# A change to a kernel

A Trainium2 kernel in raw Bass. Each change is traced through the code before it is run; then its result is given, and at the end why.

## The inputs

From the reference program:

~~~python
D_MODEL = 1024
BATCH = 1
SEQ = 512
DEPTH = 1
DEC_BATCH = 8
DEC_SEQ = 4
PAST_LEN = 4096
PAGE_SIZE = 128
N_META = 16
MIX_WIDTH = D_MODEL
GDN_WIDTH = MIX_WIDTH // 2
CONF_WIDTH = MIX_WIDTH - GDN_WIDTH
GDN_HEAD_DIM = 128
GDN_HEADS = GDN_WIDTH // GDN_HEAD_DIM
GDN_CONV = 4
GDN_CHUNK = 64
QKV_WIDTH = 3 * GDN_WIDTH
CONF_CONV = 31
IN_WIDTH = QKV_WIDTH + GDN_WIDTH + 2 * GDN_HEADS + 2 * CONF_WIDTH
N_KEYS = 128
N_EXPERTS = N_KEYS * N_KEYS
PEER_HEADS = 8
PEER_KEY_DIM = 128
PEER_TOPK = 16
PEER_BLOCK = 128
DT_MIN = 0.001
DT_MAX = 0.1
EPS = 1e-6
kernel_name = 'gdn_conformer_peer_hybrid_step'
_drawn_inputs = setup_inputs
def setup_inputs(seed: int = 0) -> dict:
    key = jax.random.key(seed)
    ks = jax.random.split(key, 24)
    f32 = jnp.float32
    def nrm(k, shape, scale):
        return scale * jax.random.normal(k, shape, f32)
    dt = jnp.exp(jax.random.uniform(ks[7], (DEPTH, GDN_HEADS), f32, math.log(DT_MIN), math.log(DT_MAX)))
    return {
        'x_prompt': nrm(ks[0], (BATCH, SEQ, D_MODEL), 1.0),
        'x_sample': nrm(ks[1], (DEC_BATCH, DEC_SEQ, D_MODEL), 1.0),
        'state_gdn': nrm(ks[2], (DEPTH, DEC_BATCH, GDN_HEADS, GDN_HEAD_DIM, GDN_HEAD_DIM), 0.05),
        'state_qkv_conv': nrm(ks[3], (DEPTH, DEC_BATCH, GDN_CONV - 1, QKV_WIDTH), 1.0),
        'state_conf_conv': nrm(ks[4], (DEPTH, DEC_BATCH, CONF_CONV - 1, CONF_WIDTH), 1.0),
        'meta_tokens': nrm(ks[5], (N_META, D_MODEL), 1.0),
        'norm_mix_w': 1.0 + nrm(ks[6], (DEPTH, D_MODEL), 0.02),
        'w_in': nrm(ks[8], (DEPTH, D_MODEL, IN_WIDTH), D_MODEL ** -0.5),
        'conv_qkv_w': nrm(ks[9], (DEPTH, GDN_CONV, QKV_WIDTH), GDN_CONV ** -0.5),
        'a_log': jnp.log(jax.random.uniform(ks[10], (DEPTH, GDN_HEADS), f32, 1.0, 16.0)),
        'dt_bias': dt + jnp.log(-jnp.expm1(-dt)),
        'gdn_norm_w': 1.0 + nrm(ks[11], (DEPTH, GDN_HEAD_DIM), 0.02),
        'conf_dw_w': nrm(ks[12], (DEPTH, CONF_CONV, CONF_WIDTH), CONF_CONV ** -0.5),
        'conf_dw_b': nrm(ks[13], (DEPTH, CONF_WIDTH), 0.02),
        'conf_ln_w': 1.0 + nrm(ks[14], (DEPTH, CONF_WIDTH), 0.02),
        'conf_ln_b': nrm(ks[15], (DEPTH, CONF_WIDTH), 0.02),
        'w_out': nrm(ks[16], (DEPTH, MIX_WIDTH, D_MODEL), MIX_WIDTH ** -0.5),
        'norm_ffn_w': 1.0 + nrm(ks[17], (DEPTH, D_MODEL), 0.02),
        'w_query': nrm(ks[18], (DEPTH, D_MODEL, PEER_HEADS * 2 * PEER_KEY_DIM), D_MODEL ** -0.5),
        'sub_keys': nrm(ks[19], (DEPTH, PEER_HEADS, 2, N_KEYS, PEER_KEY_DIM), PEER_KEY_DIM ** -0.5),
        'expert_u': nrm(ks[20], (DEPTH, N_EXPERTS, D_MODEL), D_MODEL ** -0.5),
        'expert_v': nrm(ks[21], (DEPTH, N_EXPERTS, D_MODEL), PEER_HEADS ** -0.5),
        'final_norm_w': 1.0 + nrm(ks[22], (D_MODEL,), 0.02),
    }
def setup_inputs(seed=0):
    import zlib
    import numpy as np
    out = dict(_drawn_inputs(seed))
    spreads = {}
    factors = {'gdn_norm_w': 36.311,
     'conf_ln_w': 29.482,
     'conf_ln_b': 30.477,
     'final_norm_w': 22.467,
     'norm_ffn_w': 16.386}
    for name, (base, spread) in spreads.items():
        noise = np.random.default_rng([zlib.crc32(name.encode()), seed]).standard_normal(out[name].shape)
        drawn = base * np.exp(spread * noise) if base else spread * noise
        out[name] = jnp.asarray(drawn.astype(out[name].dtype))
    for name, factor in factors.items():
        out[name] = (out[name] * factor).astype(out[name].dtype)
    return out
~~~

## The kernel

This version passes the check below. Parts that the changes do not touch are left out, as marked.

~~~python
from contextlib import ExitStack
import numpy as np
import concourse.bass as bass
from concourse import mybir
F32 = mybir.dt.float32
F32R = mybir.dt.float32r
U32 = mybir.dt.uint32
BF16 = mybir.dt.bfloat16
ALU = mybir.AluOpType
ACT = mybir.ActivationFunctionType
AX = mybir.AxisListType
P = 128
D = 1024
KT = D // P
META, SEQ, NSEQ, STEPS = 16, 512, 8, 4
TP = META + SEQ
TS = NSEQ * STEPS
NT = TP + TS
TB = 112
NTB = NT // TB
HALF = NT // 2
HEADS, DH = 4, 128
QC, CC = 4, 31
QKV, GW, CW = 1536, 512, 512
NQ, NG = QKV // P, CW // P
INW = QKV + GW + 2 * HEADS + 2 * CW
QEXT = (QC - 1) + TP
QSEG = (QC - 1) + STEPS
CEXT = (CC - 1) + TP
CSEG = (CC - 1) + STEPS
PH, KD, NK, TOPK = 8, 128, 128, 16
# ... lines 32 to 82 left out
class Steps:
    def __init__(self, sem, counts):
        self.sem, self.counts, self.n = sem, counts, 0
    def op(self, ins, *name):
        ins.then_inc(self.sem, 1)
        self.n += 1
        if name:
            self.counts[name] = self.n
        return ins
    def now(self, eng):
        if self.n:
            eng.wait_ge(self.sem, self.n)
    def wait(self, eng, *name):
        eng.wait_ge(self.sem, self.counts.get(name, 1))
def linear_blocks():
    z0, ab0 = QKV, QKV + GW
    v0 = ab0 + 2 * HEADS
    blocks = [("ab", 0, [("in", ab0, P)])]
    blocks += [("qkv", i, [("in", WB * i, WB)]) for i in range(QKV // WB)]
    glu = [("glu", c, [("in", v0 + P * c, P), ("in", v0 + CW + P * c, P)]) for c in range(NG)]
    z = [("z", i, [("in", z0 + WB * i, WB)]) for i in range(GW // WB)]
    blocks[1:1] = [glu[0]]
    blocks += [glu[1], z[0], z[1], glu[3], glu[2]]
    blocks += [("out", i, [("out", WB * i, WB)]) for i in range(D // WB)]
    blocks += [("query", i, [("query", WB * i, WB)]) for i in range(2 * PH * KD // WB)]
# ... lines 108 to 113 stand in the diff
def build(nc, ins, outs, counts):
    (x_prompt, x_sample, state_gdn, state_qkv, state_conf, meta, norm_mix_w, w_in, conv_qkv_w, a_log,
     dt_bias, gdn_norm_w, conf_dw_w, conf_dw_b, conf_ln_w, conf_ln_b, w_out, norm_ffn_w, w_query,
     sub_keys, expert_uT, expert_u, expert_v, final_norm_w) = ins
# ... lines 118 to 125 left out
    with ctx:
        def at(name, shape, dt, word):
            return nc.alloc_sbuf_tensor_at(name, shape, dt, offset=base + 4 * word)
# ... lines 129 to 131 left out
        def place(name, shape, dt=F32, region="all"):
            words = int(np.prod(shape[1:])) * mybir.dt.size(dt) // 4
            words = -(-words // 8) * 8
            t = at(name, shape, dt, used[region])
            used[region] += words
            assert used[region] <= room
            return t
# ... lines 139 to 148 left out
        seq_of = place("seq_of", [TS, NSEQ])
        ones = place("ones", [P, P])
        iota = place("iota", [P, P])
        cols = place("cols", [P, 61])
        dwcols = place("dwcols", [P, CC * NG])
# ... lines 154 to 156 left out
        xT = place("xT", [P, 2, KT, NT], F32R)
# ... lines 158 to 168 left out
        qext = place("qext", [P, 2, QEXT + NSEQ * QSEG], region="m")
        w_g = used["m"]
        used["m"] += -(-(CEXT + NSEQ * CSEG) // 8) * 8
        gext = [at(f"gext{i}", [P, CEXT + NSEQ * CSEG], F32, w)
                for i, w in enumerate((w_g, w_wrow, raws + 3 * KT * WB, raws + 3 * KT * WB + D))]
        gate = place("gate", [P, NT], region="m")
        qkvT = place("qkvT", [P, NQ, NT], region="m")
        cT = place("cT", [P, NG, NT], region="m")
        abT = at("abT", [2 * HEADS, NT], F32, used["m"] - NT)
        zT = place("zT", [P, HEADS, NT], region="m")
# ... lines 179 to 185 stand in the diff
        WQ = place("WQ", [P, HEADS, NSEQ, 2 * STEPS], region="m")
        gls = place("gls", [P, NSEQ, HEADS], region="m")
        gm = place("gm", [TS, NSEQ, HEADS], region="m")
        gdn0 = used["m"]
        used["c"] = gdn0
        crow = place("crow", [61, P], region="c")
        dwrow = place("dwrow", [CC * NG, P], region="c")
        sconf = place("sconf", [120, 2, CW], region="c")
        sqkv = place("sqkv", [NSEQ * (QC - 1), QKV], region="c")
        scT = place("scT", [P, NG, NSEQ * (CC - 1)], region="c")
        used["d"] = gdn0
        used["d1"] = w_xT
        def delta_set(i, region):
            B = {}
            for name, shape in (("KH", [P, HEADS, DH]), ("KHT", [P, HEADS, P]), ("KE", [P, HEADS, DH]),
                                ("RA", [P, HEADS, 2, DH]), ("RB", [P, HEADS, 2, DH])):
                B[name] = place(f"{name}_{i}", shape, region=region)
            B["M"] = [place(f"M{m}_{i}", [P, HEADS, P], region=region) for m in range(8)]
# ... lines 204 to 207 left out
        assert used["d1"] <= w_xT + 2 * KT * NT
# ... lines 209 to 231 left out
        eqx = at("eqx", [P, 2 * PH, 2 * NT], BF16, w_xT)
# ... lines 233 to 242 left out
        SS = [at(f"SS{i}", [P, NSEQ, DH], F32, raws + KT * WB + 1024 * i) for i in range(HEADS)]
        CN = at("CN", [TB, 2, CW], F32, raws + 3 * KT * WB)
        lnst = at("lnst", [TB, NTB, 6 + 2 + 2], F32, late + 1088)
        sqb = [at(f"sqb{i}", [P, NT], F32, m0 + 512 + 1024 * i) for i in range(2)]
        RA2 = at("RA2", [P, 3 * CW], F32, raws)
        KTM = at("KTM", [TS, NSEQ * DH], F32, gdn0 + 512 * 3)
        ONB = [at(f"ONB{i}", [P, HEADS, DH], F32, raws + 3 * KT * WB + D + 512 * i) for i in range(2)]
        RA3 = at("RA3", [CC - 1 + TS, CW], F32, late + 1176 + 832)
# ... lines 251 to 275 left out
        V = Steps(sem("vector_done"), counts.setdefault("V", {}))
        A = Steps(sem("scalar_done"), counts.setdefault("A", {}))
        T = Steps(sem("tensor_done"), counts.setdefault("T", {}))
        G = Steps(sem("gpsimd_done"), counts.setdefault("G", {}))
# ... lines 280 to 303 left out
        nb = len(BLOCKS)
        first = {k: next(b for b in range(nb) if BLOCKS[b][0] == k) for k in ("ab", "out", "query")}
        raw_count = []
        for b in range(nb):
            raw_count.append(len(BLOCKS[b][2]) + (raw_count[b - 4] if b >= 4 else 0))
# ... lines 309 to 329 left out
        for n, _ in groups(0) + groups(SAMPLE):
# ... lines 331 to 340 left out
        def turn(n, ci):
            if ci >= LN:
                return LN_AT[n][0] + LN_AT[n][1] * (ci - LN), ci
            if n in ON_STEP:
                return ON_FIRST[ci] + ON_STEP[n], ci
# ... lines 346 to 361 stand in the diff
                pass
        GROUPS = sorted([(n, ci, e) for ci in range(LN) for n, e in groups(ci) if n != "sw"]
                        + [(n, LN + t, e) for t in range(NTB) for n, e in (("cs", V), ("cn", V), ("ln", A))],
                        key=lambda x: turn(x[0], x[1]))
        RING = [4, 5, 6, 7, 0, 1, 2]
        WHERE = {(n, ci): i for i, (n, ci, _) in enumerate(GROUPS)}
# ... lines 368 to 390 left out
        def unit_read(eng, u):
            b = max(b for b in range(nb) if UNIT0[b] <= u)
            (V if BLOCKS[b][0] == "out" else A).wait(eng, "unit", u)
        def rows(i, c, ci, width):
            return tok[0:c, i, ci, :].unsqueeze(2).to_broadcast([c, HEADS, width])
        def ostore(ci):
            if ci < 4:
                return qkvT[:, 2 * HEADS:3 * HEADS, CHUNKS[ci][0]:CHUNKS[ci][0] + P]
            return OS[0:CHUNKS[ci][1], ci - 4]
        SC_AB, SC_CUM, SC_QK = 2, 5, first["out"] - HEADS
        assert SET[SAMPLE] == 0
        for i in range(2):
            of_set = [ci for ci in FIRST if SET[ci] == i]
            for a, b in zip(of_set, of_set[1:]):
                assert turn("o1" if a == SAMPLE else "su", a)[0] < FIRST[b]
# ... lines 406 to 415 stand in the diff
            def load_rows(dst, s):
                sp.dma_start(dst[0:META, 0, :], meta).then_inc(s[0], 16)
                for t in range(NTB):
                    lo, hi = max(t * TB - META, 0), min((t + 1) * TB - META, SEQ)
                    r0 = META if t == 0 else 0
                    sp.dma_start(dst[r0:r0 + hi - lo, t, :], x_prompt[0, lo:hi, :]).then_inc(s[t], 16)
                sp.dma_start(dst[TB - TS:TB, NTB - 1, :], x_sample.rearrange("b s d -> (b s) d")
                             ).then_inc(s[NTB - 1], 16)
            def load_rows2(dst, s):
                sp.dma_start(dst[:, 0, :], x_prompt[0, 0:TSP, :]).then_inc(s, 16)
                sp.dma_start(dst[0:DB, 1:ND, :],
                             x_prompt[0, TSP:TSP + (ND - 1) * DB, :].rearrange("(t p) d -> p t d", p=DB)
                             ).then_inc(s, 16)
                sp.dma_start(dst[0:LASTP, ND, :], x_prompt[0, SEQ - LASTP:SEQ, :]).then_inc(s, 16)
                sp.dma_start(dst[LASTP:DB, ND, :], x_sample.rearrange("b s d -> (b s) d")).then_inc(s, 16)
# ... lines 431 to 434 left out
            def mixer_io():
                sp.dma_start(conf_sample[0][:, 0:CC - 1 - STEPS, :], state_conf[0][:, STEPS:CC - 1, :]
                             ).then_inc(out_done, 16)
                for hh in range(HEADS):
                    V.wait(sp, "low", first["out"] + hh // 2)
# ... lines 440 to 442 left out
                sp.dma_start(qkv_prompt[0, 0], RA2[0:QC - 1, 0:QKV]).then_inc(out_done, 16)
                for s in range(1, STEPS):
                    sp.dma_start(qkv_sample[0][:, s - 1, :],
                                 RA2[QC - 1 + s:QC - 1 + s + STEPS * (NSEQ - 1) + 1:STEPS, 0:QKV]
                                 ).then_inc(out_done, 16)
                sp.dma_start(conf_prompt[0, 0], RA3[0:CC - 1, :]).then_inc(out_done, 16)
                sp.dma_start(conf_sample[0][:, CC - 1 - STEPS:, :], RA3[CC - 1:, :]).then_inc(out_done, 16)
                V.wait(sp, "su", SAMPLE - 1)
                sp.dma_start(gdn_prompt[0, 0].rearrange("h k v -> k h v"), state[:]).then_inc(out_done, 16)
                sp.wait_ge(out_done, 16 * 8)
# ... lines 453 to 459 stand in the diff
                    load_rows2(h, h_in)
                    load_row(norm_ffn_w, row_in[1])
                if b == first["out"] + 3:
                    sp.dma_start(keysrow[:], sub_keys[0].rearrange("h p k d -> k (h p) d")).then_inc(keys_in, 16)
                if b in (first["out"] + 4, first["out"] + 5):
                    for hh in (2 * (b - first["out"] - 4), 2 * (b - first["out"] - 4) + 1):
# ... lines 466 to 468 left out
                    sp.wait_ge(ss_out, 32 * (b - first["out"] - 3))
                if b >= 4:
                    V.wait(sp, "low", b - 4)
                at_ = 0
                for name, c0, n in BLOCKS[b][2]:
# ... lines 474 to 476 left out
                if b == first["query"] + 5:
# ... lines 478 to 482 left out
            def load_pair(m):
                slot = (m + 1) % 4
                if m < 4:
                    V.wait(sp, "low", nb - 1 - (nb - 1 - slot) % 4)
# ... lines 487 to 490 left out
                if m < NK // 2:
                    src = expert_uT[2 * m:2 * m + 2].rearrange("k p t e -> p k (t e)")
                else:
                    src = Vw[:, 2 * m - NK:2 * m - NK + 2, :]
                sp.dma_start(RAWP[:, slot], src).then_inc(pair_in[slot], 16)
# ... lines 496 to 560 left out
        def _(pool):
            n = 0
            for dst, src in (
# ... lines 564 to 573 left out
                pool.dma_start(dst, src).then_inc(small_in, 16)
                n += 1
            assert n == 10
            def op(ins, *name):
                G.op(ins, *name)
                G.now(pool)
# ... lines 580 to 600 left out
            within(same_s[:], STEPS, 0.0, True)
            op(pool.memset(seq_of[:], 1.0))
            within(seq_of[:], STEPS, 0.0, False)
            op(pool.tensor_copy(tri_s[:], tri[0:TS, 0:TS]))
            within(tri_s[:], STEPS, 0.0, True)
            op(pool.tensor_copy(neg_s[:], neg[0:TS, 0:TS]))
            within(neg_s[:], STEPS, -BIG, True)
            op(pool.tensor_copy(pos_s[:], pos[0:TS, 0:TS]))
            within(pos_s[:], STEPS, BIG, True)
            op(pool.iota(iota[:], pattern=[[1, P]], base=0, channel_multiplier=0,
                         allow_small_or_imprecise_dtypes=True), "masks")
            T.wait(pool, "xT", 1, NTB - 1, 1)
            V.wait(pool, "xn", 1, NTB - 1)
            op(pool.memset(qext[:, :, 0:QC - 1], 0.0))
            op(pool.memset(gext[0][:, 0:CC - 1], 0.0))
# ... lines 616 to 641 stand in the diff
                    in_offset=bass.IndirectOffsetOnAxis(ap=idx[:, s_ % PAIRS:s_ % PAIRS + 1], axis=0)
                ).then_inc(rowg_in[s_ % 4], 16)
            for n in range(NK):
                pool.wait_ge(u_high, n + 1)
# ... lines 646 to 648 left out
                for s_ in GATHER_AT.get(n, ()):
# ... lines 650 to 661 left out
        def _(pe):
            mm = pe.matmul
            G.wait(pe, "ident")
            def constants():
                pe.wait_ge(small_in, 160)
                pe.transpose(bank[4][:, 0:61], crow[:], ident[0:61, 0:61])
                T.op(pe.transpose(bank[4][:, 128:128 + CC * NG], dwrow[:], ident[0:CC * NG, 0:CC * NG]), "cols")
                for c in range(NQ):
                    last = pe.transpose(bank[5][:, 24 * c:24 * c + 24], sqkv[:, P * c:P * c + P], ident[0:24, 0:24])
                T.op(last, "sqT")
                for c in range(NG):
# ... lines 673 to 675 left out
                T.op(last, "scT")
# ... lines 677 to 687 left out
            def linear(b, between=lambda n: None):
                kind, _, parts = BLOCKS[b]
                V.wait(pe, "low", b)
# ... lines 691 to 709 left out
            def scalars(b):
                if b == SC_AB:
                    unit_read(pe, UNIT0[first["ab"] + 1] - 1)
                    V.wait(pe, "scT")
# ... lines 714 to 744 left out
            V.wait(pe, "ab")
# ... lines 746 to 763 left out
            def tile(ci):
# ... lines 765 to 849 left out
                if s_:
                    for hh in range(HEADS):
# ... lines 852 to 855 left out
                        for q in range(NSEQ):
# ... lines 857 to 866 left out
                else:
# ... lines 868 to 873 left out
                    each("qs", lambda b2, i, hh: mm(b2[0:c, i * P:(i + 1) * P], qkvT[:, hh, c0:c0 + c],
# ... lines 875 to 884 left out
                                                          ident[0:c, 0:c]), c, (V, "onb"))
            def ln_tile(ci):
                t = ci - LN
                if ci == ROOTS:
# ... lines 889 to 897 stand in the diff
                                            ident[:])
                    T.op(last, n, ci)
                yield "ln"
                V.wait(pe, "cn", ci)
                free_bank("ln", ci)
                for c in range(NG):
# ... lines 904 to 906 left out
            side_by_side(tile, ln_tile)
            T.counts["mixer", "last"] = T.n
# ... lines 909 to 922 left out
            for b in range(first["out"], first["query"] - 1):
                linear(b)
                sample_state(b - first["out"] + 1)
            def last_out(n):
# ... lines 927 to 933 left out
                for t in {2: (0,), 3: (1,), 4: (2, 3, 4)}.get(n, ()):
# ... lines 935 to 937 left out
            linear(first["query"] - 1, last_out)
            unit_read(pe, UNIT0[first["query"]] - 1)
            V.wait(pe, "xlow", 2, NTP - 1, 1)
            def score(ct):
                unit_read(pe, UNIT0[first["query"]] + 2 * ct + 1)
# ... lines 943 to 948 left out
            for b in range(first["query"], nb):
                linear(b)
                i = b - first["query"]
# ... lines 952 to 1018 left out
        def _(act):
            def fn(out, in_, f, *name, **kw):
                return A.op(act.activation(out, in_, f, **kw), *name)
# ... lines 1022 to 1027 left out
            def square(k, t):
# ... lines 1029 to 1035 left out
                A.now(act)
# ... lines 1037 to 1040 left out
            def xhigh(k, t):
                c0, n = tile_rows(k, t)
                for i in range(2):
                    T.wait(act, "xT", k, t, i)
                    fn(xT[:, 0, 4 * i:4 * i + 4, c0:c0 + n],
                       norm_bank(k, t, i)[:, 0:4 * n].rearrange("p (k n) -> p k n", k=4), ACT.Copy,
                       "xhigh", k, t, i)
            def seqs(ap):
                return ap.rearrange("p (q s) -> p q s", q=NSEQ)
            def evacuate(b):
                kind, i, _ = BLOCKS[b]
                for u in range(UNIT0[b], UNIT0[b + 1]):
# ... lines 1053 to 1055 left out
                    src = bk[:, 0:HALF]
                    cols_ = slice(half * HALF, (half + 1) * HALF)
                    T.wait(act, "unit", u)
                    if kind == "ab":
                        fn(abT[:, cols_], bk[0:2 * HEADS, 0:HALF], ACT.Copy, "unit", u)
                    elif kind == "z":
                        fn(zT[:, 2 * i + m, cols_], src, ACT.Silu, "unit", u)
                    elif kind == "query":
# ... lines 1064 to 1066 left out
                        fn(qT[:, ct % 2, half * PHALF:(half + 1) * PHALF], bk[:, 0:PHALF], ACT.Copy, "unit", u)
                    elif kind == "qkv":
                        c = 2 * i + m
                        e = c % 2
                        if half == 0:
                            if c >= 2:
                                V.wait(act, "qconv", c - 2)
                            fn(qext[:, e, QC - 1:QC - 1 + HALF], src, ACT.Copy, "unit", u)
                        else:
                            k = TP - HALF
                            x = seqs(qext[:, e, QEXT:])
                            fn(qext[:, e, QC - 1 + HALF:QEXT], bk[:, 0:k], ACT.Copy)
                            fn(x[:, :, QC - 1:], seqs(bk[:, k:HALF]), ACT.Copy)
                            if c == 0:
                                V.wait(act, "sqT")
                            fn(x[:, :, 0:QC - 1], seqs(sqT[:, c, :]), ACT.Copy)
                            fn(qtail[:, c, :], bk[:, k - (QC - 1):HALF], ACT.Copy, "unit", u)
                    elif kind == "glu":
                        if n == 0 and i == 1:
                            V.wait(act, "xn", 1, NTB - 1)
                        if n == 0 and i >= 2:
                            V.wait(act, "low", first["out"] - 2)
                        k = TP - HALF
                        if n == 0:
                            fn(gext[i][:, CC - 1:CC - 1 + HALF], src, ACT.Copy, "unit", u)
                        elif n == 1:
                            x = seqs(gext[i][:, CEXT:])
                            fn(gext[i][:, CC - 1 + HALF:CEXT], bk[:, 0:k], ACT.Copy)
# ... lines 1095 to 1101 stand in the diff
                            fn(gate[:, cols_], src, ACT.Sigmoid, "unit", u)
            def silu(c):
                V.wait(act, "qconv", c)
                fn(qkvT[:, c, :], qkvT[:, c, :], ACT.Silu, "silu", c)
# ... lines 1106 to 1122 left out
            G.wait(act, "zeros")
            def scalars(b):
                if b == SC_AB:
                    V.wait(act, "ab")
                    fn(tok[:, X2], tok[:, BETA], ACT.Exp, scale=-1.0)
                    fn(tok[:, X3], tok[:, GD], ACT.Abs)
                    A.now(act)
# ... lines 1130 to 1140 left out
                if b >= SC_QK - 1 and b < SC_QK - 1 + HEADS:
                    for c in (2 * (b - SC_QK + 1), 2 * (b - SC_QK + 1) + 1):
                        if c >= 2:
                            T.wait(act, "qk2", c - 2)
                        A.now(act)
                        fn(sqb[c % 2][:], qkvT[:, c, :], ACT.Square, "qk2", c)
            done = 0
            for b in range(first["out"]):
                evacuate(b)
                while done < 2 * sum(x[0] == "qkv" for x in BLOCKS[:b]):
# ... lines 1151 to 1155 left out
            A.counts["qtail",] = A.n
# ... lines 1157 to 1160 left out
            V.wait(act, "low", first["out"] - 1)
# ... lines 1162 to 1211 left out
            def ln_tile(ci):
# ... lines 1213 to 1253 left out
            def hi_u(n):
# ... lines 1255 to 1257 left out
                act.activation(ws(n)[:, 0], raw(n), ACT.Copy).then_inc(u_high, 1)
            def hi_v(e):
# ... lines 1260 to 1265 left out
                act.activation(ws(n)[:, 0], raw(n), ACT.Copy).then_inc(v_high, 1)
# ... lines 1267 to 1308 left out
            for e in range(NK):
# ... lines 1310 to 1314 left out
                act.activation(AR[:, e % 4, 0, :], act2[:, e // 2 % 3, e % 2, :], ACT.Copy).then_inc(a_high, 1)
# ... lines 1316 to 1335 left out
        def _(dve):
            def op(ins, *name):
                return V.op(ins, *name)
            def chain(ins, *name):
                V.op(ins, *name)
                V.now(dve)
            tt = dve.tensor_tensor
            def low(b):
                n = sum(x[2] for x in BLOCKS[b][2])
                A.wait(dve, "high", b)
                op(tt(WR[:, b % 2, 1, :, 0:n], RAW[:, b % 4, :, 0:n], WR[:, b % 2, 0, :, 0:n].bitcast(F32),
                      ALU.subtract), "low", b)
            def rsqrt_in(src, dst, scale):
                chain(dve.tensor_scalar(dst, src, scale, EPS, ALU.mult, ALU.add))
            def xnorm(k, t):
                A.wait(dve, "ss", k, t)
                op(dve.tensor_scalar(ss[:, 8 + t:9 + t], ss[:, t:t + 1], 1.0 / D, EPS, ALU.mult, ALU.add), "ms", k, t)
# ... lines 1353 to 1368 left out
            def scalars(b):
                if b == SC_AB:
                    G.wait(dve, "masks")
                    T.wait(dve, "ab")
                    for ci, (c0, c) in enumerate(CHUNKS):
                        op(tt(tok[0:c, GD, ci, :], bank[4][0:c, 8 * ci:8 * ci + 4], dtb[0:c, 0:HEADS], ALU.add))
                        op(dve.tensor_copy(tok[0:c, BETA, ci, :], bank[4][0:c, 8 * ci + 4:8 * ci + 8]), "ab")
                elif b == SC_AB + 1:
                    A.wait(dve, "exps")
                    op(dve.tensor_scalar(tok[:, X2], tok[:, X2], 1.0, None, ALU.add))
                    chain(dve.tensor_scalar(tok[:, X3], tok[:, X3], 1.0, None, ALU.add), "exps")
                    op(dve.reciprocal(tok[:, BETA], tok[:, X2]))
                elif b == SC_AB + 2:
                    A.wait(dve, "ln")
                    chain(dve.scalar_tensor_tensor(tok[:, GD], tok[:, GD], 0.0, tok[:, X3], ALU.max, ALU.add))
# ... lines 1384 to 1386 left out
                    op(tt(gm[:], tok[0:TS, GD, SAMPLE, :].unsqueeze(1).to_broadcast([TS, NSEQ, HEADS]),
                          seq_of[:].unsqueeze(2).to_broadcast([TS, NSEQ, HEADS]), ALU.mult), "gm")
                elif b == SC_CUM:
                    T.wait(dve, "cum")
                    op(dve.tensor_copy(gls[:].rearrange("p b h -> p (b h)"), bank[6][:, 0:TS]))
                    for ci, (c0, c) in enumerate(CHUNKS):
                        n = c if ci == SAMPLE else P
                        op(dve.tensor_copy(tok[0:c, GC, ci, :], bank[5][0:c, 8 * ci:8 * ci + 4]))
# ... lines 1395 to 1413 stand in the diff
                if t:
                    xlow(1, t - 1)
                if t == 2:
                    low(0)
            xlow(1, NTB - 1)
            low(1)
            T.wait(dve, "cols")
            op(dve.tensor_copy(cols[:], bank[4][:, 0:61]))
            op(dve.tensor_copy(dwcols[:], bank[4][:, 128:128 + CC * NG]))
            T.wait(dve, "sqT")
            op(dve.tensor_copy(sqT[:].rearrange("p c n -> p (c n)"), bank[5][:, 0:24 * NQ]), "sqT")
            T.wait(dve, "scT")
# ... lines 1426 to 1432 stand in the diff
                    for c in (2 * i, 2 * i + 1):
# ... lines 1434 to 1449 stand in the diff
                    x = gext[c][:, CC - 1:CEXT]
                    xs = gext[c][:, CEXT:].rearrange("p (q s) -> p q s", q=NSEQ)
                    A.wait(dve, "unit", UNIT0[b] + 3)
                    op(tt(x, x, gate[:, 0:TP], ALU.mult))
                    chain(tt(xs[:, :, CC - 1:], xs[:, :, CC - 1:],
                             gate[:, TP:].rearrange("p (q s) -> p q s", q=NSEQ), ALU.mult), "glu", c)
# ... lines 1456 to 1469 stand in the diff
                op(dve.tensor_scalar(tok[0:c, RK, ci, :], bank[7][0:c, 8 * ci + 4:8 * ci + 8], EPS, None, ALU.add),
                   "qk2")
            A.wait(dve, "rqk")
# ... lines 1473 to 1479 left out
            chain(dve.tensor_copy(RA3[:], bank[7][0:CC - 1 + TS, :]), "tails")
            def tile(ci):
# ... lines 1482 to 1485 left out
                def src(n, width=c, heads=HEADS, rows_=c):
# ... lines 1487 to 1493 left out
                chain(tt(KH[0:c], src("k", P), rows(RK, c, ci, P), ALU.mult), "k", ci)
# ... lines 1495 to 1497 left out
                op(tt(RA[0:c, :, 0, :], src("v", P), rows(BETA, c, ci, P), ALU.mult), "v", ci)
                V.counts["RA", ci] = V.n
                yield "gb"
                chain(tt(sq_(M[7]), src("gb"), rows(GC, c, ci, c), ALU.subtract), "gb", ci)
                op(tt(sq_(M[6]), sq_(M[7]), mask(pos_s if s_ else pos), ALU.add))
                op(tt(sq_(M[5]), sq_(M[7]), mask(neg_s if s_ else neg), ALU.add), "arg", ci)
# ... lines 1504 to 1506 left out
                chain(tt(sq_(L), src("kk"), sq_(M[6]), ALU.mult), "kk", ci)
# ... lines 1508 to 1512 left out
                op(tt(AT[0:c, :, 0:c], src("kq"), sq_(M[5]), ALU.mult), "kq", ci)
# ... lines 1514 to 1517 left out
                op(dve.tensor_copy(sq_(M[3]), src("pt2")), "pt2", ci)
                yield "t1"
                chain(tt(sq_(M[4]), sq_(M[4]), src("t1"), ALU.add), "t1", ci)
                if not s_:
                    yield "pt4"
                    op(dve.tensor_copy(sq_(M[6]), src("pt4")), "pt4", ci)
                    yield "t2"
                    chain(tt(sq_(M[4]), sq_(M[4]), src("t2"), ALU.add), "t2", ci)
                    yield "t3"
                    chain(tt(sq_(M[4]), sq_(M[4]), src("t3"), ALU.add), "t3", ci)
                if c == P:
                    yield "nt"
                    op(dve.tensor_copy(sq_(M[1]), src("nt")), "nt", ci)
# ... lines 1531 to 1537 left out
                if c == P:
                    A.wait(dve, "r0a", ci)
                    for n, x, y, f in (("r1", RB, RA, ALU.add), ("r2", RA, RB, ALU.add), ("r3", RB, RA, ALU.subtract)):
                        for i, ab in enumerate("ab"):
                            yield n + ab
                            if i == 0:
                                V.now(dve)
                            op(tt(two(y, i), two(x, i), src(n + ab, 256, 2), f), n + ab, ci)
                    R = RA
                if s_:
                    yield "sw", HEADS - 1
                    T.wait(dve, "swh", HEADS - 1)
                    sv = gbank("sw", ci)[:, 0:256].rearrange("p (g x) -> p g x", x=2 * STEPS)
                    for i in range(2):
                        op(dve.tensor_copy(M[2][:, i, :].rearrange("p (g x) -> p g x", x=STEPS),
                                           sv[:, :, STEPS * i:STEPS * (i + 1)]), "sw", ci)
                yield "ws"
                V.now(dve)
                if c != P:
                    A.wait(dve, "r0a", ci)
                chain(tt(VN[0:c], R[0:c, :, 0, :], src("ws", P), ALU.subtract), "ws", ci)
                O = ostore(ci)
                yield "qs"
                op(tt(O, src("qs", P), rows(EQ, c, ci, P), ALU.mult), "qs", ci)
                yield "o1"
                chain(tt(M[3][0:c], src("o1", P), rows(RQ, c, ci, P), ALU.mult), "o1", ci)
                chain(tt(O, O, M[3][0:c], ALU.add))
                chain(tt(M[3][0:c], O, O, ALU.mult))
                chain(dve.tensor_reduce(tok[0:c, OSS, ci, :], M[3][0:c], AX.X, ALU.add))
                op(dve.tensor_scalar(tok[0:c, OSS, ci, :], tok[0:c, OSS, ci, :], 1.0 / DH, EPS, ALU.mult, ALU.add),
                   "oss", ci)
                if not s_:
                    yield "su"
                    chain(tt(state[:], state[:], rows(EGL, P, ci, P), ALU.mult))
                    chain(tt(state[:], state[:], src("su", P, HEADS, P), ALU.add), "su", ci)
# ... lines 1573 to 1580 left out
                op(dve.scalar_tensor_tensor(qkvT[:, 0:HEADS, c0:c0 + c], src("on", c, HEADS, P), cols[:, 60:61],
                                            zT[:, :, c0:c0 + c], ALU.mult, ALU.mult), "on", ci)
            def ln_tile(ci):
# ... lines 1584 to 1594 left out
                op(dve.tensor_scalar(lnst[:, t, 8:9], lnst[:, t, 7:8], EPS, None, ALU.add), "cvar", ci)
                yield "cn"
                T.wait(dve, "cn", ci)
                if t >= 2:
# ... lines 1599 to 1605 stand in the diff
                op(tt(KTM[:].rearrange("p (b d) -> p b d", b=NSEQ),
                      SETS[0]["KE"][0:TS, hh, :].unsqueeze(1).to_broadcast([TS, NSEQ, DH]),
                      seq_of[:].unsqueeze(2).to_broadcast([TS, NSEQ, DH]), ALU.mult), f"ktm{hh}", SAMPLE)
                dve.wait_ge(ss_in[hh], 16)
                S_ = SS[hh]
                op(tt(S_[:], S_[:], gls[:, :, hh:hh + 1].to_broadcast([P, NSEQ, DH]), ALU.mult))
                yield
                V.now(dve)
                for i in range(2):
                    T.wait(dve, f"su{hh}{i}", SAMPLE)
                    op(tt(S_[:, 4 * i:4 * i + 4], S_[:, 4 * i:4 * i + 4],
                          gbank(f"su{hh}{i}", SAMPLE)[:, :].rearrange("p (q n) -> p q n", q=4), ALU.add),
                       f"su{hh}{i}", SAMPLE)
                V.counts["ss", hh] = V.n
            chain(dve.memset(lnst[0:1, 0, 0:1], 0.0), "delta")
            state_ = sample_state(0)
            next(state_)
# ... lines 1623 to 1625 left out
            V.counts["mixlow", "last"] = V.n
            for _ in state_:
                pass
            state_ = sample_state(1)
            next(state_)
            V.counts["mixer", "last"] = V.n
            for b in range(first["out"], first["query"]):
                i = BLOCKS[b][1]
# ... lines 1634 to 1636 left out
                for t in range(NTP):
# ... lines 1638 to 1640 left out
                    op(tt(x, x, bank[(UNIT0[b] + t) % 4][0:n, 0:WB], ALU.add), "unit", UNIT0[b] + t)
                    V.counts["h2", t] = V.n
                    if b == first["query"] - 1:
# ... lines 1644 to 1647 left out
                for _ in state_:
                    pass
                if i < HEADS - 2:
                    state_ = sample_state(i + 2)
                    next(state_)
                if b < first["query"] - 1:
                    low(b + 2)
            V.counts["h2", "last"] = V.n
# ... lines 1656 to 1658 left out
            low(first["query"] + 1)
            def top(best_, besti_, v, n):
                for c in range(n):
                    op(dve.max(best_(c)[:, 0:8], v(c)))
                V.now(dve)
# ... lines 1664 to 1882 left out
def kernel(**inputs):
    from concourse import bacc
    from concourse.bass_utils import run_bass_kernel_spmd
    counts = {}
    for _ in range(2):
# ... lines 1888 to 1901 left out
~~~

## The check

Each version is built for the chip and then run in the instruction-level simulator with its race detector on. The run must end, and the outputs must be finite and agree with the reference within bounds. A version can fail by a data race, a semaphore race, a deadlock, NaN or inf, wrong values, a read of memory that it has not written, or a refusal by the build. The simulator fills memory that was never written with NaN and refuses most reads of bytes that still belong to an earlier tile.

## Change 1, to the kernel above

~~~diff
--- before.py
+++ after.py
@@ -108,6 +108,7 @@
     return blocks
 BLOCKS = linear_blocks()
 GLUS = [b for b, x in enumerate(BLOCKS) if x[0] == "glu"]
+CONV_BY = {2: 5, 3: 10, 4: 16, 5: 21, 6: 26, 7: CC, 9: CC + 12, 10: CC + 26, 11: 2 * CC + 4, 12: 2 * CC + 10}
 UNIT0 = [0]
 for _kind, _, _parts in BLOCKS:
     UNIT0.append(UNIT0[-1] + (NTP if _kind == "out" else 2 * sum(n for _, _, n in _parts) // P))
@@ -179,7 +180,7 @@
         sqT = place("sqT", [P, NQ, NSEQ * (QC - 1)], region="m")
         qtail = place("qtail", [P, NQ, (QC - 1) + TS], region="m")
         ctail = place("ctail", [P, NG, (CC - 1) + TS], region="m")
-        ctmp = place("ctmp", [P, NT], region="m")
+        taps = place("taps", [P, NSEQ * STEPS, CC], region="m")
         tok = place("tok", [P, 14, len(CHUNKS), HEADS], region="m")
         state = place("state", [P, HEADS, DH], region="m")
         dtb = place("dtb", [P, 2 * HEADS], region="m")
@@ -346,16 +347,13 @@
             late_ = HEADS - 1 if ci == SAMPLE and not isinstance(n, tuple) and STEP[n] > STEP["sw"] else 0
             return FIRST[ci] + STEP[n] + late_, ci
         def side_by_side(tile, ln_tile, filler=iter(())):
-            n = 0
             tiles = {ci: (tile if ci < LN else ln_tile)(ci) for ci in range(ROOTS + 1)}
             step = {ci: next(t, None) for ci, t in tiles.items()}
             step = {ci: n_ for ci, n_ in step.items() if n_}
             while step:
                 ci = min(step, key=lambda c: turn(step[c], c))
                 step[ci] = next(tiles[ci], None)
-                n += 1
-                if n % 3 == 0:
-                    next(filler, None)
+                next(filler, None)
                 if step[ci] is None:
                     del step[ci]
             for _ in filler:
@@ -406,10 +404,8 @@
         def mixer_out(k):
             return qkvT[:, k, :] if k < HEADS else cT[:, k - HEADS, :]
         GD, BETA, X2, X3, GC, EG, GL, EL, RQ, RK, BEG, EGL, OSS, EQ = range(14)
-        def conv_parts(dst, dstq, src, srcq, j):
-            d3 = dstq.rearrange("p (q s) -> p q s", q=NSEQ)
-            s3 = srcq.rearrange("p (q s) -> p q s", q=NSEQ)
-            return (dst, src[:, j:j + TP]), (d3, s3[:, :, j:j + STEPS])
+        def windows(seqs_, n):
+            return bass.AP(seqs_.tensor, seqs_.offset, [seqs_.ap[0], seqs_.ap[1], [1, STEPS], [1, n]])
         block = ctx.enter_context(nc.Block())
         @block.sync
         def _(sp):
@@ -453,7 +449,7 @@
             for b in range(nb):
                 if b == first["out"] + 2:
                     mixer_io()
-                    G.wait(sp, "cconv", 2)
+                    V.wait(sp, "cconv", 2)
                     V.wait(sp, "mixlow", "last")
                     T.wait(sp, "mixer", "last")
                     A.wait(sp, "mixer", "last")
@@ -616,26 +612,6 @@
             op(pool.memset(gext[1][:, 0:CC - 1], 0.0))
             op(pool.memset(tok[:], 1.0))
             op(pool.memset(state[:], 0.0), "zeros")
-            for c in (0, 2):
-                if c == 2:
-                    V.wait(pool, "low", first["out"] - 2)
-                    op(pool.memset(gext[2][:, 0:CC - 1], 0.0))
-                V.wait(pool, "glu", c)
-                for j in range(CC):
-                    w = dwcols[:, NG * j + c:NG * j + c + 1]
-                    parts = conv_parts(cT[:, c, 0:TP], cT[:, c, TP:], gext[c][:, 0:CEXT], gext[c][:, CEXT:], j)
-                    tmp = ctmp[:, 0:TP], ctmp[:, TP:].rearrange("p (q s) -> p q s", q=NSEQ)
-                    for (d, x), t_ in zip(parts, tmp):
-                        if j == 0:
-                            G.op(pool.tensor_scalar(d, x, w, cols[:, 48 + c:49 + c], ALU.mult, ALU.add))
-                        else:
-                            G.op(pool.tensor_scalar(t_, x, w, None, ALU.mult))
-                    G.now(pool)
-                    if j:
-                        for (d, x), t_ in zip(parts, tmp):
-                            G.op(pool.tensor_tensor(d, d, t_, ALU.add))
-                        G.now(pool)
-                G.counts["cconv", c] = G.n
             def gather(table, s_):
                 pool.indirect_dma_start(
                     out=rowg[:, s_ % 4, :], out_offset=None, in_=table,
@@ -889,9 +865,7 @@
                     return
                 for n in ("cs", "cn"):
                     yield n
-                    G.wait(pe, "cconv", 2)
-                    V.wait(pe, "cconv", 1)
-                    V.wait(pe, "cconv", 3)
+                    V.wait(pe, "cconv", 2)
                     free_bank(n, ci)
                     for c in range(NG):
                         last = pe.transpose(gbank(n, ci)[0:TB, c * P:(c + 1) * P], cT[:, c, t * TB:(t + 1) * TB],
@@ -1095,7 +1069,7 @@
                             fn(x[:, :, CC - 1:], seqs(bk[:, k:HALF]), ACT.Copy, "unit", u)
                             if i == 0:
                                 V.wait(act, "scT")
-                            fn(x[:, :, 0:CC - 1], seqs(scT[:, i, :]), ACT.Copy)
+                            fn(x[:, :, 0:CC - 1], seqs(scT[:, i, :]), ACT.Copy, "seqs", i)
                         else:
                             if n == 2 and b > GLUS[0]:
                                 V.wait(act, "glu", BLOCKS[max(g for g in GLUS if g < b)][1])
@@ -1395,19 +1369,36 @@
                         op(dve.tensor_copy(tok[0:n, GL, ci, :], bank[5][0:n, 8 * ci + 4:8 * ci + 8]))
                     V.now(dve)
                     op(tt(tok[:, EL], tok[:, GL], tok[:, GC], ALU.subtract), "cum")
+            def conformer_seqs(c):
+                if c == 1:
+                    T.wait(dve, "ab")
+                n = NSEQ * STEPS
+                x = gext[c][:, CEXT:].rearrange("p (q s) -> p q s", q=NSEQ)
+                w = dwcols[:, c:]
+                A.wait(dve, "seqs", c)
+                chain(tt(taps[:].rearrange("p (q s) j -> p q s j", q=NSEQ), windows(x, CC),
+                         bass.AP(w.tensor, w.offset, [w.ap[0], [0, NSEQ], [0, STEPS], [NG, CC]]), ALU.mult))
+                chain(dve.tensor_reduce(cT[:, c, TP:], taps[:], AX.X, ALU.add))
+                op(dve.tensor_scalar(cT[:, c, TP:], cT[:, c, TP:], cols[:, 48 + c:49 + c], None, ALU.add))
             def conformer_conv(c):
-                if c == NG - 1:
-                    T.wait(dve, "ab")
+                d = cT[:, c, 0:TP]
                 for j in range(CC):
                     w = dwcols[:, NG * j + c:NG * j + c + 1]
+                    x = gext[c][:, j:j + TP]
                     V.now(dve)
-                    for d, x in conv_parts(cT[:, c, 0:TP], cT[:, c, TP:], gext[c][:, 0:CEXT], gext[c][:, CEXT:], j):
-                        if j == 0:
-                            op(dve.tensor_scalar(d, x, w, cols[:, 48 + c:49 + c], ALU.mult, ALU.add))
-                        else:
-                            op(dve.scalar_tensor_tensor(d, x, w, d, ALU.mult, ALU.add))
+                    if j == 0:
+                        op(dve.tensor_scalar(d, x, w, cols[:, 48 + c:49 + c], ALU.mult, ALU.add))
+                    else:
+                        op(dve.scalar_tensor_tensor(d, x, w, d, ALU.mult, ALU.add))
                     V.counts["cconv", c] = V.n
                     yield
+            glus = [BLOCKS[b][1] for b in GLUS]
+            convs = (None for c in glus for _ in conformer_conv(c))
+            pieces = [0]
+            def conv_to(n):
+                while pieces[0] < n:
+                    next(convs)
+                    pieces[0] += 1
             op(dve.memset(ss[:], 1.0), "ss0", 1)
             for t in range(NTB):
                 xnorm(1, t)
@@ -1426,7 +1417,6 @@
             for i in range(2):
                 chain(dve.tensor_copy(scT[:, 2 * i:2 * i + 2, :].rearrange("p c n -> p (c n)"),
                                       bank[6 + i][:, 0:480]), "scT")
-            conv1 = conformer_conv(1)
             for b in range(first["out"]):
                 kind, i, _ = BLOCKS[b]
                 if kind == "qkv":
@@ -1434,16 +1424,21 @@
                         e = c % 2
                         A.wait(dve, "unit", UNIT0[b] + 2 * (c % 2) + 1)
                         G.wait(dve, "zeros")
+                        x, d = qext[:, e, :], qkvT[:, c, 0:TP]
+                        xs = qext[:, e, QEXT:].rearrange("p (q s) -> p q s", q=NSEQ)
+                        n = NSEQ * STEPS * QC
+                        tp = taps[:].rearrange("p n j -> p (n j)")[:, n * e:n * (e + 1)]
+                        op(tt(tp.rearrange("p (q s j) -> p q s j", q=NSEQ, s=STEPS), windows(xs, QC),
+                              bass.AP(cols[:].tensor, cols[:, c:].offset,
+                                      [cols[:].ap[0], [0, NSEQ], [0, STEPS], [NQ, QC]]), ALU.mult))
                         for j in range(QC):
                             w = cols[:, NQ * j + c:NQ * j + c + 1]
-                            if j:
-                                V.now(dve)
-                            for d, x in conv_parts(qkvT[:, c, 0:TP], qkvT[:, c, TP:], qext[:, e, 0:QEXT],
-                                                   qext[:, e, QEXT:], j):
-                                if j == 0:
-                                    op(dve.tensor_scalar(d, x, w, None, ALU.mult))
-                                else:
-                                    op(dve.scalar_tensor_tensor(d, x, w, d, ALU.mult, ALU.add))
+                            if j == 0:
+                                chain(dve.tensor_scalar(d, x[:, j:j + TP], w, None, ALU.mult))
+                            else:
+                                chain(dve.scalar_tensor_tensor(d, x[:, j:j + TP], w, d, ALU.mult, ALU.add))
+                        chain(dve.tensor_reduce(qkvT[:, c, TP:], tp.rearrange("p (n j) -> p n j", j=QC), AX.X,
+                                                ALU.add))
                         V.counts["qconv", c] = V.n
                 elif kind == "glu":
                     c = i
@@ -1456,14 +1451,13 @@
                     op(dve.tensor_copy(ctail[:, c, 0:CC - 1], x[:, TP - (CC - 1):]))
                     op(dve.tensor_copy(ctail[:, c, CC - 1:].rearrange("p (q s) -> p q s", q=NSEQ),
                                        xs[:, :, CC - 1:]), "ctail")
-                    if c == NG - 1:
+                    if c >= 2:
                         op(dve.memset(gext[c][:, 0:CC - 1], 0.0))
+                    conformer_seqs(c)
                 if b + 2 < nb:
                     low(b + 2)
                 scalars(b)
-                if b > GLUS[1]:
-                    for _ in range(-(-CC // (first["out"] - GLUS[1] - 1))):
-                        next(conv1, None)
+                conv_to(CONV_BY.get(b, 0))
             T.wait(dve, "qk2", 2 * HEADS - 1)
             for ci, (c0, c) in enumerate(CHUNKS):
                 op(dve.tensor_scalar(tok[0:c, RQ, ci, :], bank[7][0:c, 8 * ci:8 * ci + 4], EPS, None, ALU.add))
@@ -1599,7 +1593,7 @@
                     T.wait(dve, "ln", ci - 2)
                 op(dve.tensor_scalar(CN[:, t % 2, :], gbank("cn", ci)[0:TB, :], lnst[:, t, 6:7], lnst[:, t, 9:10],
                                      ALU.subtract, ALU.mult), "cn", ci)
-            side_by_side(tile, ln_tile, conformer_conv(3))
+            side_by_side(tile, ln_tile, convs)
             def sample_state(hh):
                 if hh:
                     T.wait(dve, f"su{hh - 1}1", SAMPLE)
~~~

### Trace

1. The diff, in order.
 - `CONV_BY`: how many convolution pieces are emitted by each block.
 - `ctmp` ([P,560]) becomes `taps` ([P,32,31]) in region "m".
 - `side_by_side`: one filler piece per step instead of one per three.
 - `conv_parts` gives way to `windows`, a hand-built access pattern.
 - sync: waits on V instead of G for `("cconv", 2)`.
 - pool: the convolutions of groups 0 and 2 go, with the `gext[2]` memset and the waits on `low` and `glu`.
 - PE: three waits become `V.wait(pe, "cconv", 2)`.
 - ACT: the history copy is named `"seqs", i`.
 - dve: `conformer_seqs`, `conformer_conv`, `convs`, `conv_to`, the qkv convolution, the `c >= 2` memset, the filler.

2. Block numbers. With WB = 256, `linear_blocks` gives ab 0, glu0 1, qkv 2..7, glu1 8, z 9 and 10, glu3 11, glu2 12, out from 13. So GLUS = [1, 8, 11, 12] and `glus` = [0, 1, 3, 2]. Pieces 1..31 are group 0, 32..62 group 1, 63..93 group 3, 94..124 group 2. `CONV_BY` reaches 5 at b=2, 31 at b=7, 43 at b=9, 57 at b=10, 66 at b=11, 72 at b=12. Group 1 starts at b=9, after its glu at 8. Group 3 starts at b=11, and `conv_to` stands after that block's glu branch. Group 2 begins only in the mixer. No piece precedes its `glu`.

3. Is every column of `gext` written before a piece reads it? Group 0's padding is the pool memset under "zeros"; the first pieces are emitted at b=2, after `G.wait(dve, "zeros")` in the qkv branch. Group 1's padding is under the same count. Groups 2 and 3 get `dve.memset(gext[c][:, 0:CC - 1], 0.0)` in the glu branch, replacing pool's; each piece opens with `V.now(dve)`. The memset lands in RAW slot 3, last used by block 11's weights, whose `low(11)` was emitted at b=9 on this engine. It touches columns 0..29, while ACT writes columns from 30 on. Data columns follow `A.wait(dve, "unit", UNIT0[b] + 3)` and the chained multiplies.

4. The sequence part. `conformer_seqs(c)` reads `gext[c][:, CEXT:]`: history by ACT under "seqs", new steps by the chained multiply. `A.wait(dve, "seqs", c)` names a count that ACT now sets, and unit +3 is later still on ACT. Weights `dwcols` were copied by dve, with chains between.

5. Indices of the hand-built patterns. `windows(x, 31)`: partition, [34,8], [1,4], [1,31]; the highest index in a segment is 3+30 = 33 of 34. For qext: [7,8], [1,4], [1,4], highest 6 of 7. `dwcols` from c with step 4, 31 times: at most 120+3 = 123 of 124. `cols` with step 12, 4 times: at most 36+11 = 47, below the bias at 48. Each stays inside its row, and dim 0 is the tensor's own partition step. Three free dims fit the three 3-D patterns the Trainium skill gives for `tensor_tensor`. All operands are fp32 in SBUF starting at partition 0, so no quadrants differ.

6. Reuse of `taps`. The qkv code uses words 0..127 for e=0 and 128..255 for e=1. Its `op(tt(tp...))` is followed by chains, so the product has landed before `tensor_reduce`, and the reduce is chained too. `conformer_seqs` chains both its product and its reduce. Every later write to `taps` therefore follows a completed read. The skill warns that the DRAIN does not make same-engine read-after-write safe; here the semaphore waits do. `V.counts["qconv", c]` is set after the reduce, so ACT's silu and its reuse of qext are held for it.

7. Are the values the same? Group tail: sum over j of x[s+j]·w[j], then the bias at `cols[:, 48 + c]`; the prompt part adds its bias at j=0. For qkv the tail has no bias, as before. Finite and equal up to summation order.

8. `abT` lies on `cT[:, 3, :]` (the last 560 words of cT). The old guard was `T.wait(dve, "ab")` at c=3. The new one is at c==1, block 8, which precedes the seqs of 3 at block 11 on the same engine; `scalars(2)` had also waited for it. Closed.

9. Can the filler deadlock with the layer norm? PE holds "cs" until V's last piece of group 2, and dve's "cs" code waits for PE. Pieces left: 124−72 = 52, one per step, so they end at step 52. In the earlier code group 3 needed 31 pieces at one per three steps, step 93, and PE's "cs" waited for that count; that version ran, so dve's first "cs" lies beyond step 93. 52 is well before it. Pieces wait only on V itself.

10. Overlays in RAW slot 3. CN covers `gext[2]` (words 0..829 of 1024). It is written after `T.wait(dve, "cn", ci)`, whose transposes wait for cconv 2. ONB covers `gext[3]`; group 3 now ends at step 21 instead of 93, so its reads end earlier. Sync's load of block 15 into slot 3 waits for V's cconv 2, which being later than 0, 1 and 3 covers all groups, the seqs parts included.

11. What went with pool's block? Its waits on `glu` and `low` only served the removed operations. The next pool work is behind `pool.wait_ge(u_high, n + 1)`, far later. `G.counts["cconv", ...]` has no printed waiter left. Counts come from a first pass, so PE and sync read V's final number for cconv 2.

12. Does `sqb[1]` at `m0 + 512 + 1024` touch `gext[0]` while pieces 27..31 run at b=7? Where m0 lies is in lines left out. Pool's slower reads of the same buffer had no printed guard against ACT either, so the printed lines show no new exposure. Region "m" grows by 992−560 = 432 words, 1728 bytes; the total cannot be formed, since `room` is left out.

13. Weighing: no fault stands. The riskiest new access is dve's convolution of group 2 inside the mixer, whose gext lies under CN; PE's `V.wait(pe, "cconv", 2)` and the 52-step count close it. Left over are the space assertion and the overlay at m0. The forecast is a pass.

Verdict before the run: it passes the check (chance of passing: 80 in 100).

### Result

The version passed the check. It also gave the right result on a Trainium2 chip.

## Why change 1 passed

A near version failed with a data race:

~~~text
RaceCondition: Single-core race (core 0)
WRITE(taps_97) without proper synchronization with prior op WRITE(sqb0_162) which is Activation instruction #127, but this WRITE is only synchronized with Activation instructions through #123.
Prior Instruction I-15083 : ACT Activation wait:S[scalar_done]>=126 out=[dt.float32@sqb0_162_set:[[560, 128], [1, 560]]] in=[dt.float32@qkvT_79_set:[[6720, 128], [1, 560]], 0, 1, 0] func=ActivationFunctionType.Square  update:S[scalar_done]++1
[cut]
~~~

From that version to this one:

~~~diff
--- before.py
+++ after.py
@@ -181,4 +181,5 @@
         qtail = place("qtail", [P, NQ, (QC - 1) + TS], region="m")
         ctail = place("ctail", [P, NG, (CC - 1) + TS], region="m")
+        taps = place("taps", [P, NSEQ * STEPS, CC], region="m")
         tok = place("tok", [P, 14, len(CHUNKS), HEADS], region="m")
         state = place("state", [P, HEADS, DH], region="m")
@@ -194,5 +195,4 @@
         sqkv = place("sqkv", [NSEQ * (QC - 1), QKV], region="c")
         scT = place("scT", [P, NG, NSEQ * (CC - 1)], region="c")
-        taps = place("taps", [P, NSEQ * STEPS, CC], region="c")
         used["d"] = gdn0
         used["d1"] = w_xT
@@ -1375,6 +1375,5 @@
                 n = NSEQ * STEPS
                 x = gext[c][:, CEXT:].rearrange("p (q s) -> p q s", q=NSEQ)
-                w = dwcols[:, c:].rearrange("p (j g) -> p j g", g=NG) if c == 0 else \
-                    bass.AP(dwcols[:].tensor, dwcols[:, c:].offset, [dwcols[:].ap[0], [NG, CC]])
+                w = dwcols[:, c:]
                 A.wait(dve, "seqs", c)
                 chain(tt(taps[:].rearrange("p (q s) j -> p q s j", q=NSEQ), windows(x, CC),
~~~

The place that could most easily break is the address of `taps`, because dve writes it with no wait for ACT's squares. Here it is `taps = place("taps", [P, NSEQ * STEPS, CC], region="m")`, between `ctail` and `tok`, before `gdn0 = used["m"]` is taken, so its 992 words lie below `gdn0`.

The near version placed it in region "c" behind `scT`. From `gdn0` that is 128+128+1024+1536+960 = 3776 words up, ending at 4768. The message names the pair: a write to `taps_97` and ACT's `Square` into `sqb0_162`, number 127, with the writer synchronised only through 123. As `sqb[0]` is 560 words from `m0 + 512`, the overlap puts `m0` between 2704 and 4256 words above `gdn0`. The `taps` write is likely the product in `conformer_seqs(1)` at block 8. Its ACT waits are for "seqs" and "unit", while the squares start at that block, after `evacuate(b)`.

The rule comes from the message: two engines' writes to the same bytes need an ordering wait. Moving `taps` to "m" removes the overlap. Within dve, `chain` orders each product, reduce and reuse of `taps`.

The trace in hindsight. Steps 6 and 9 carry most of the forecast: `taps` reuse is chained, and 124−72 = 52 filler pieces end before step 93. The trace never asked whether another buffer shares the bytes of the new `taps`; step 6 covers only its reuse on dve. Step 12 came nearest, asking about `sqb[1]` and `gext[0]`. It rested on left-out lines for `m0` and `room`, and leaned on the old pool code. The near message answers the first: `m0` lies above `gdn0`, so `sqb` is clear of `gext[0]`, which is below it. The build answers the space doubt.

To carry over. When a change adds a scratch buffer to a region that fixed-address buffers overlay later, compare its word range with each overlay and check that its last use is ordered against the overlay's writer on the other engine.
